# A change to a kernel

A Trainium2 kernel in raw Bass. Each change is traced through the code before it is run; then its result is given, and at the end why.

## The inputs

From the reference program:

~~~python
D_MODEL = 1024
BATCH = 1
SEQ = 512
DEPTH = 2
N_MEM = 256
N_MIXERS = 2
N_A = (DEPTH + 1) // 2
N_B = DEPTH // 2
MIX_WIDTH = D_MODEL
MEM_HEADS = 4
MEM_HEAD_DIM = MIX_WIDTH // 4 // MEM_HEADS
MEM_WIDTH = MEM_HEADS * MEM_HEAD_DIM
MIXER_WIDTH = MIX_WIDTH - MEM_WIDTH
GLA_HEADS = 4
GLA_DV = MIXER_WIDTH // GLA_HEADS
GLA_DK = GLA_DV // 2
GLA_HK = GLA_HEADS * GLA_DK
GLA_GATE_RANK = 16
GLA_GATE_TAU = 16.0
GLA_CHUNK = 64
GLA_IN = 2 * GLA_HK + MIXER_WIDTH + GLA_GATE_RANK + MEM_WIDTH + MIX_WIDTH
DIL_GROUPS = ((128, 1), (512, 4), (2048, 16))
DIL_HEADS = 6
DIL_HEAD_DIM = MIXER_WIDTH // DIL_HEADS
DIL_IN = len(DIL_GROUPS) * 3 * MIXER_WIDTH + MEM_WIDTH + MIX_WIDTH
ROPE_THETA = 500000.0
ROPE_DIM = DIL_HEAD_DIM // 4
NORM_EPS = 1e-6
GRID_W = 64
CTX_LEN = 256
HEAD_DIM = 64
ROPE_THETA_2 = 10000.0
Q_BLOCK = 128
RMS_EPS = 1e-6
H_A = 8
NOPE_A = 64
ROPE_A = 32
V_A = 64
Q_LORA = 384
KV_LORA = 256
H_B = 8
KV_B = 2
G_B = H_B // KV_B
H_C = 16
WIN_R = 8
WIN_C = 16
def setup_inputs(seed=0):
    out = dict(first_inputs(seed))
    for name, value in second_inputs(seed + 1).items():
        if name != "x":
            out[name + "_2"] = value
    return out
def setup_inputs(seed=0):
    import zlib
    import numpy as np
    out = dict(_drawn_inputs(seed))
    spreads = {}
    factors = {'mem_norm_w': 8.0,
     'gla_norm_w': 3.603,
     'norm_mix_2': 3.303,
     'mla_q_norm_2': 8.0,
     'mla_kv_norm_2': 3.005,
     'gqa_q_norm_2': 8.0,
     'gqa_k_norm_2': 7.578,
     'na_rpb_2': 6.588,
     'moe_b_rg_2': 5.02,
     'moe_b_re_2': 5.18}
    for name, (base, spread) in spreads.items():
        noise = np.random.default_rng([zlib.crc32(name.encode()), seed]).standard_normal(out[name].shape)
        drawn = base * np.exp(spread * noise) if base else spread * noise
        out[name] = __import__('jax').numpy.asarray(drawn.astype(out[name].dtype))
    for name, factor in factors.items():
        out[name] = (out[name] * factor).astype(out[name].dtype)
    return out
~~~

## The kernel

This version passes the check below. Parts that the changes do not touch are left out, as marked.

~~~python
from contextlib import ExitStack
import numpy as np
import concourse.bass as bass
from concourse import mybir
F32 = mybir.dt.float32
U32 = mybir.dt.uint32
ALU = mybir.AluOpType
ACT = mybir.ActivationFunctionType
AX = mybir.AxisListType.X
P = 128
D = 1024
KT = D // P
# ... lines 13 to 27 left out
class Marks:
    def __init__(self, counter, stage):
        self.counter, self.stage, self.sem, self.count = counter, stage, counter.sem, 0
    def up(self, key=None):
        s = self.counter
        s.count += 1
        self.count = s.count
        if key is not None:
            assert (self.stage, key) not in s.marks, (self.stage, s.name, key)
            s.marks[self.stage, key] = s.count
        return s.sem, s.unit
    def at(self, key):
        s = self.counter
        return s.sem, (1 if s.board.plan is None else s.board.plan[s.name][self.stage, key]) * s.unit
# ... lines 42 to 47 left out
    def sig(self, full, unit=1):
        if full not in self.views:
            stage, _, name = full.rpartition(".")
            if name not in self.counters:
                self.counters[name] = Signal(self, name, unit)
            assert self.counters[name].unit == unit, full
            self.views[full] = Marks(self.counters[name], stage)
        return self.views[full]
# ... lines 56 to 59 left out
def shape_constants():
# ... lines 61 to 63 left out
    c["ident"] = np.eye(P, dtype=np.float32)
# ... lines 65 to 74 left out
    half = 16
    inv = np.float32(500000.0) ** (-np.arange(half, dtype=np.float32) / np.float32(half))
# ... lines 77 to 90 left out
    cb, sb = axial(64)
# ... lines 92 to 115 left out
def build(nc, A, out, plan):
    ctx = ExitStack()
    with ctx:
        board = Board(nc, ctx, plan)
        sig, dma = board.sig, board.dma
        T, S, V, G, Q = nc.tensor, nc.scalar, nc.vector, nc.gpsimd, nc.sync
        named = {}
        def sb(stack, name, shape, dt=F32):
            named[name] = named.get(name, -1) + 1
            name = f"{name}_{named[name]}" if named[name] else name
            return stack.enter_context(nc.sbuf_tensor(name, shape, dt))
# ... lines 127 to 131 left out
        ident = sb(ctx, "ident", [P, P])
# ... lines 133 to 135 left out
        hrow = [hrows[:, n, :] for n in range(2)]
        eps_c = sb(ctx, "eps_c", [P, 1])
        cv = sb(ctx, "cv", [P, KT, 2])
        mods = nc.dram_tensor("mods", [2, 2, 6 * D], F32, kind="Internal").ap()
# ... lines 140 to 156 left out
        def mm_acc(out_ap, pairs):
            n = len(pairs)
            for j, (a, b) in enumerate(pairs):
# ... lines 160 to 170 left out
        def setup():
# ... lines 172 to 176 left out
            Q.dma_start(ident[:], A["c_ident"]).then_inc(*const_in.up("ident"))
# ... lines 178 to 191 left out
        class FirstNorm:
# ... lines 193 to 230 left out
            def tensor(self):
                for j in range(len(self.tiles)):
                    T.wait_ge(*f_rows.at((self.name, j)))
                    for g in range(2):
                        if j >= 2:
                            T.wait_ge(*(f_copied_s if g else f_copied_v).at((self.name, j - 2)))
                        for k in range(4):
                            ins = T.transpose(PS[:, self.banks[j % 2][g], k * P:(k + 1) * P],
                                              self.rows[j][:, (4 * g + k) * P:(4 * g + k + 1) * P], ident[:])
                        ins.then_inc(*f_turned.up((self.name, j, g)))
        lat_norm = FirstNorm("x", [X[:, CT + n, :] for n in range(LT)], gn0, [hrow[n % 2] for n in range(LT)], hT,
# ... lines 242 to 245 left out
        class Attention:
# ... lines 247 to 261 left out
            def groups(self, u):
                nb = u["n"] // P
                by_v = (lambda i: i == 1 and nb < 7) if self.v_copies is None else self.v_copies
                return [(i, g0, min(4, nb - g0), by_v(i)) for i, g0 in enumerate(range(0, nb, 4))]
# ... lines 266 to 273 left out
            def dve_score(self, u, x):
                src, w, st = self.src(u, x), self.Pr[x % self.n_p], self.stat[x % 4]
                V.wait_ge(*self.scores.at((self.name, x)))
                if u["bias"]:
# ... lines 278 to 280 left out
                    for k, (o, a, m) in enumerate(parts):
# ... lines 282 to 299 left out
            def pe_turn(self, u, x):
# ... lines 301 to 303 left out
                for i, g0, m, by_v in gs:
# ... lines 305 to 308 left out
                    for j in range(m):
                        ins = T.transpose(PS[:, self.pt_banks[i], j * P:(j + 1) * P],
                                          w[:, (g0 + j) * P:(g0 + j + 1) * P], ident[:])
# ... lines 312 to 344 left out
        def spread(first, last, steps):
            return [(first + k * (last - first + 1) // len(steps), f) for k, f in enumerate(steps)]
        def unit_order(items, per_item, steps, turn_first):
            total = items * per_item
            order = [[f for _, f in steps(0)]]
            later = [(at + (j - 1) * per_item, f) for j in range(1, items) for at, f in steps(j)]
            for x in range(-3, total):
                here = [("score", x + 3)] if x + 3 < total else []
                if 0 <= x + 1 < total:
                    here.append(("turn", x + 1))
# ... lines 355 to 358 left out
                order.append(here + [f for at, f in later if at == x])
            return order
# ... lines 361 to 370 left out
        def load_mem_w(layer, w_in, q_off, i):
            wkv = A["w_memkv"][layer]
            for j, (w, c) in enumerate(((w_in, q_off + P * i), (wkv, P * i), (wkv, P * i + 256))):
                Q.dma_start(mem_w(i)[j][:, :, 0, :], w_cols(w, c, P)).then_inc(
                    *w_mem_got[i].up(layer if j == 2 else None))
        def memory_attention(layer, more_loads):
            name = f"memory{layer}"
            UNITS = 2 * LT
            with ExitStack() as st:
# ... lines 380 to 394 left out
                order = [("project", 0), ("score", 0), ("score", 1), ("project", 1)]
                for x in range(UNITS):
                    order.append(("turn", x))
                    if x + 2 < UNITS:
                        order.append(("score", x + 2))
                    if x:
                        order.append(("values", x - 1))
                order.append(("values", UNITS - 1))
                def tensor():
                    for what, x in order:
# ... lines 405 to 419 left out
                        elif what == "score":
# ... lines 421 to 430 left out
                        elif what == "turn":
# ... lines 432 to 434 left out
                            for j in range(4):
                                ins = T.transpose(PS[:, T_BANK, j * P:(j + 1) * P],
                                                  Pr[x % 3][:, j // 2, j % 2 * P:(j % 2 + 1) * P], ident[:])
# ... lines 438 to 447 left out
                def scalar():
                    for what, x in order:
# ... lines 450 to 452 left out
                        elif what == "score":
# ... lines 454 to 461 left out
                        elif what == "turn":
# ... lines 463 to 466 left out
                def vector():
                    for what, x in order:
# ... lines 469 to 473 left out
                        elif what == "score":
# ... lines 475 to 482 left out
                        elif what == "turn":
# ... lines 484 to 505 left out
        def gate_project_norm(name, w_out, wg, tiles, last=None):
            nt = LT
            with ExitStack() as st:
# ... lines 509 to 523 left out
                def sync():
# ... lines 525 to 529 left out
                    else:
                        Q.dma_start(gains[0][:], bcast(A["final_norm_w"], D)).then_inc(*gains_in.up())
                        Q.dma_start(gains[1][:], bcast(mods[0, 0, D:2 * D], D)).then_inc(*gains_in.up())
                        Q.dma_start(gains[2][:], bcast(mods[0, 0, 0:D], D)).then_inc(*gains_in.up())
# ... lines 534 to 536 left out
                        Q.dma_start(cg[1], bcast(mods[0, 1, D:2 * D], D)).then_inc(*gains_in.up())
                        Q.dma_start(cg[2], bcast(mods[0, 1, 0:D], D)).then_inc(*gains_in.up(name))
                def turn(i):
                    n = tiles[i]
                    T.wait_ge(*gated.at((name, nt + n)))
                    for g in range(2):
                        if i:
                            T.wait_ge(*(copied_s if g else copied_v).at((name, i - 1)))
                        for k in range(4):
                            ins = T.transpose(PS[:, g, k * P:(k + 1) * P],
                                              OT[:, CT + n, (4 * g + k) * P:(4 * g + k + 1) * P], ident[:])
                        ins.then_inc(*turned.up((name, i, g)))
                def turn_normed(i):
                    T.wait_ge(*normed.at((name, i)))
                    for g in range(2):
                        if i:
                            T.wait_ge(*(n_copied_s if g else n_copied_v).at((name, i - 1)))
                        for k in range(4):
                            ins = T.transpose(PS[:, 2 + g, k * P:(k + 1) * P],
                                              hrow[i % 2][:, (4 * g + k) * P:(4 * g + k + 1) * P], ident[:])
                        ins.then_inc(*n_turned.up((name, i, g)))
                def turn_context(t):
                    T.wait_ge(*normed.at((name, "ctx", t)))
                    for g in range(2):
                        T.wait_ge(*((n_copied_s if g else n_copied_v).at((name, "ctx", 0)) if t else
                                    (copied_s if g else copied_v).at((name, nt - 1))))
                        for k in range(4):
                            ins = T.transpose(PS[:, g, k * P:(k + 1) * P],
                                              c_rows[:, t, (4 * g + k) * P:(4 * g + k + 1) * P], ident[:])
# ... lines 566 to 569 left out
                def tensor():
                    for x, (c, n) in enumerate(gates):
# ... lines 572 to 577 left out
                    turn(0)
                    turn(1)
                    T.wait_ge(*wo_got.at(name))
                    for i, n in enumerate(tiles):
# ... lines 582 to 588 left out
                        if i + 2 < nt:
                            turn(i + 2)
# ... lines 591 to 596 left out
                def root(i, src, a, z, up, junk):
                    for j, rows_ in enumerate(src):
# ... lines 599 to 613 left out
                def scalar():
                    for x, (c, n) in enumerate(gates):
# ... lines 616 to 624 left out
                    for i, n in enumerate(tiles):
# ... lines 626 to 660 left out
                def vector():
                    for x, (c, n) in enumerate(gates):
# ... lines 663 to 675 left out
                    for i, n in enumerate(tiles):
# ... lines 677 to 689 left out
                        h = hrow[i % 2]
# ... lines 691 to 711 left out
                return dict(turn=turn_rest,
                            lat=[n_copied_v.at((name, nt - 2)), n_copied_s.at((name, nt - 2))],
                            all=[n_copied_v.at((name, nt - 1)), n_copied_s.at((name, nt - 1))],
                            bank=lambda b: added.at((name, b)), projected=out_mm.at((name, nt - 1, 1)),
                            copied=[n_copied_v.at((name, "ctx", 1)), n_copied_s.at((name, "ctx", 1))])
        w_a = A["w_in_a"][0]
        def gla():
            DK, DV, NCH, H = 96, 192, SEQ // 64, 4
            with ExitStack() as st:
# ... lines 721 to 741 left out
                v_got, u_got, l_got, decay = sig("gla.v_s"), sig("gla_u"), sig("gla_l"), sig("gla_decay")
# ... lines 743 to 777 left out
                def tensor():
                    T.wait_ge(*const_in.at("ident"))
# ... lines 780 to 787 left out
                    for h in range(H):
# ... lines 789 to 807 left out
                        for n in range(LT):
                            ins = T.transpose(PS[:, 6, n * DK:(n + 1) * DK], gko[:, n * P:(n + 1) * P],
                                              ident[0:DK, 0:DK])
# ... lines 811 to 816 left out
                        T.wait_ge(*v_got.at(h))
# ... lines 818 to 830 left out
                def scalar():
# ... lines 832 to 838 left out
                    for h in range(H):
# ... lines 840 to 851 left out
                        for j in range(2):
                            S.copy(vv[:, 2 * j:2 * j + 2, :],
                                   PS[:, 3 + j, 0:2 * DV].rearrange("p (a b) -> p a b", a=2)).then_inc(
                                *v_got.up(h if j else None))
# ... lines 856 to 933 left out
        with ExitStack() as sg_:
            wg = gate_weights(sg_)
            memory_attention(0, lambda: load_gates("out0", wg, w_a, 1808))
            gate_project_norm("out0", A["w_out"][0], wg, list(range(LT)))
        def dilated():
            H, AW = 6, 256
            BLK, NC = AW // P, 6 * D // AW
            with ExitStack() as st:
# ... lines 942 to 944 left out
                qk2 = [[sb(st, f"qk{m}{g}", [P, 2, SEQ]) for g in range(3)] for m in range(2)]
                qk = [[[qk2[m][g][:, j, :] for j in range(2)] for g in range(3)] for m in range(2)]
                vg = [[sb(st, f"vg{m}{g}", [P, LT, P]) for g in range(3)] for m in range(2)]
                rt = sb(st, "rt", [32, 2, SEQ])
                SHARED = (7, 5)
# ... lines 950 to 963 stand in the diff
                    q_k, v_g = qk[h % 2], vg[h % 2]
                    for n in range(LT):
                        lo = max(n - 1, 0)
                        ranges = [(0, lo, n + 1), (1, 0, n + 1), (2, 0, n + 1)]
                        mcol = [(2 - (n + 1 - lo)) * P, (2 + LT - n - 1) * P, (2 + 2 * LT - n - 1) * P]
                        blocks = [(g, b) for g, a, z in ranges for b in range(a, z)]
                        def scores(o, n=n, blocks=blocks, q_k=q_k):
                            return [(o[:, x * P:(x + 1) * P], q_k[g][0][:, n * P:(n + 1) * P],
                                     q_k[g][1][:, b * P:(b + 1) * P]) for x, (g, b) in enumerate(blocks)]
                        def bias(src, dst, ranges=ranges, mcol=mcol):
                            at_, parts = 0, []
                            for (g, a, z), mc in zip(ranges, mcol):
                                wd = (z - a) * P
                                parts.append((dst[:, at_:at_ + wd], src[:, at_:at_ + wd], mask[:, mc:mc + wd]))
                                at_ += wd
# ... lines 979 to 982 left out
                def steps(h):
                    first = []
                    for g in range(3):
                        first += [("qk", (h, g, 0)), ("qk", (h, g, 1)), ("rope", (h, g))]
                    return spread(-3, 0, first) + spread(0, 1, [("v", (h, g)) for g in range(3)])
                order = []
                for x, here in enumerate(unit_order(H, LT, steps, False)):
# ... lines 990 to 996 stand in the diff
                        if lengthy[k] and beside:
# ... lines 998 to 1011 stand in the diff
                    Q.dma_start(mask[:], A["c_dil_mask"]).then_inc(*const.up())
                    Q.dma_start(cosT[:], A["c_dil_cos"]).then_inc(*const.up())
                    Q.dma_start(sinT[:], A["c_dil_sin"]).then_inc(*const.up("all"))
                    Q.wait_ge(*zeroed.last())
                    for k in range(2):
                        load_ada(k, 0)
                    for what, a in order:
                        if what == "rope":
                            h, g = a
                            Q.wait_ge(*qk_got.at((h, g, 1)))
# ... lines 1022 to 1028 left out
                                Q.wait_ge(*v_mm.at((h, g)))
                            if h + 1 < H:
                                load_dil_w(h + 1, g)
                            elif g < 2:
                                load_mem_w(1, w_b, 6912, g)
                        elif what == "ada" and a + 1 < NC:
# ... lines 1035 to 1044 stand in the diff
                        what, a = f
                        if what == "qk":
                            h, g, j = a
                            T.wait_ge(*w_got[g].at((h, g)))
                            mm_acc(bank_of(f), [(wq[g][:, k, j, :], hT[:, k, 0:SEQ]) for k in range(KT)]).then_inc(
                                *qk_mm.up(a))
                        elif what == "v":
                            h, g = a
                            bank = bank_of(f)
                            for n in range(LT):
                                ins = mm_acc(bank[:, n * P:(n + 1) * P],
                                             [(hT[:, k, n * P:(n + 1) * P], wq[g][:, k, 2, :]) for k in range(KT)])
                            ins.then_inc(*v_mm.up(a))
                        elif what == "ada":
                            bank = bank_of(f)
                            if a == 0:
# ... lines 1061 to 1076 stand in the diff
                                    T.wait_ge(*roped.at((a // LT, g)))
                            at.pe_score(units[a], a)
                        elif what == "turn":
                            at.pe_turn(units[a], a)
                        elif what == "values":
                            if a % LT == 0:
                                T.wait_ge(*v_got.at((a // LT, 2)))
                            at.pe_values(units[a], a)
# ... lines 1085 to 1093 stand in the diff
                            S.wait_ge(*qk_mm.at(a))
                            if h >= 2:
                                S.wait_ge(*at.scores.at(("dilated", (h - 1) * LT - 1)))
                            S.copy(qk[h % 2][g][j], bank).then_inc(*qk_got.up(a))
                        elif what == "v":
                            h, g = a
                            S.wait_ge(*v_mm.at(a))
                            if h >= 2:
                                S.wait_ge(*at.valued.at(("dilated", (h - 1) * LT - 1)))
# ... lines 1103 to 1116 stand in the diff
                            at.act_turn(units[a], a)
                        elif what == "values":
                            at.act_values(units[a], a)
# ... lines 1120 to 1132 stand in the diff
                            V.wait_ge(*swapped.at(a))
                            V.tensor_tensor(rt[:], rt[:], sinT[:].unsqueeze(1).to_broadcast([32, 2, SEQ]),
                                            ALU.mult).then_inc(*rope_step.up())
                            V.tensor_tensor(x, x, cosT[:].unsqueeze(1).to_broadcast([32, 2, SEQ]),
                                            ALU.mult).then_inc(*rope_step.up())
                            V.wait_ge(*rope_step.last())
                            V.tensor_tensor(x, x, rt[:], ALU.add).then_inc(*roped.up(a))
                        elif what == "score":
                            at.dve_score(units[a], a)
                        elif what == "turn":
                            at.dve_turn(units[a], a)
                sync()
                Q.wait_ge(*row_out.last())
# ... lines 1146 to 1149 left out
        flat = mods.rearrange("k v (q n) -> (k v q) n", n=192)
        m_all, b_all = hrow[0][:, 0:192], hrow[1][:, 512:704]
        b_got, biased, mods_out = dma("ada_bias"), sig("mods.normed"), dma("mods.stored")
# ... lines 1153 to 1202 left out
        def mixer_ab():
            with ExitStack() as st:
# ... lines 1205 to 1228 left out
                with ExitStack() as sw:
# ... lines 1230 to 1244 left out
                    with nc.allow_non_contiguous_dma("norm weights as columns"):
# ... lines 1246 to 1249 left out
                        for half in range(2):
                            r = slice(64 * half, 64 * half + 64)
                            Q.dma_start(gains[r, 5:6], A["gqa_q_norm_2"][0].rearrange("(p a) -> p a", a=1)).then_inc(
                                *ab_in.up())
                            Q.dma_start(gains[r, 6:7], A["gqa_k_norm_2"][0].rearrange("(p a) -> p a", a=1)).then_inc(
                                *ab_in.up("all" if half else None))
# ... lines 1256 to 1275 left out
                    def bank(i):
                        return 4 + i % 4
                    def tensor():
                        def bank_free(i):
                            if i < 4:
                                T.wait_ge(*left["bank"](4 + i))
                            else:
                                T.wait_ge(*p_got.at(key_of[i - 4]))
                        def project(i):
# ... lines 1285 to 1287 left out
                            mm_acc(PS[r, bank(i), 0:z - a], [(wx[:, k, c0:c0 + m], hT[:, k, a:z])
                                                             for k in range(KT)]).then_inc(*p_mm.up((nm, s)))
                        def sums(s):
                            a, z = SPANS[s]
                            for g, (js, summer, width) in enumerate(groups):
# ... lines 1293 to 1299 left out
                        def value(i):
                            what, n = jobs_all[i]
                            bank_free(i)
                            if what == "vb":
                                mm_acc(PS[:, bank(i), 0:P], [(hT[:, k, n * P:(n + 1) * P], wx[:, k, 800:928])
                                                             for k in range(KT)]).then_inc(*p_mm.up(("vb", n)))
                            else:
                                T.wait_ge(*normed.at((1 if n >= 3 else 0, 1)))
                                mm_acc(PS[:, bank(i), :], [(ckv[k][:, n * P:(n + 1) * P], wv[:, k, :])
# ... lines 1309 to 1314 left out
                        left["turn"]()
# ... lines 1316 to 1336 left out
                    def scalar():
                        def copy(i):
                            S.wait_ge(*p_mm.at(key_of[i]))
                            what, f = jobs_all[i]
                            if what == "part":
                                (nm, dst, r, c0, m), s = f
                                a, z = SPANS[s]
                                out_, in_ = dst[r, a:z], PS[r, bank(i), 0:z - a]
                            elif what == "vb":
                                out_, in_ = vb[:, f, :], PS[:, bank(i), 0:P]
                            else:
                                out_, in_ = va[:, f, :], PS[:, bank(i), :]
                            S.copy(out_, in_).then_inc(*p_got.up(key_of[i]))
                        def squares(s):
                            a, z = SPANS[s]
                            S.wait_ge(*p_got.last())
                            for g, (js, _, _) in enumerate(groups):
# ... lines 1354 to 1358 left out
                        def rooted(s):
                            a, z = SPANS[s]
                            for g, (js, _, width) in enumerate(groups):
# ... lines 1362 to 1417 left out
                with ExitStack() as sh:
# ... lines 1419 to 1441 left out
                    def steps(p):
# ... lines 1443 to 1447 left out
                        return [[("gq", (p, 0))], [("gq", (p, 1))], both("sum", ()), [], both("grope", ()), []]
                    order = [f for part in steps(0) for f in part]
                    for x in range(UNITS):
                        p, n = divmod(x, NT)
                        order.append(("score", x))
                        if x:
                            order.append(("late", x - 1))
                        if p + 1 < PAIRS:
                            order += steps(p + 1)[n]
                        if n % 2 and x >= 3:
                            order.append(("values", (x - 3) // 2))
                        order.append(("turn", x))
                    order += [("late", UNITS - 1), ("values", UNITS // 2 - 1)]
                    shared = [f for f in order if f[0] in ("q", "k", "rope", "gq", "sum", "grope", "values")]
                    W_BANK = {f: 6 + i % 2 for i, f in enumerate(shared)}
                    before = dict(zip(shared[2:], shared))
                    read_out = {"q": q_got, "k": k_got, "rope": r_step, "gq": q_got, "sum": ln_got, "grope": r_step,
# ... lines 1465 to 1485 left out
                    def tensor():
                        last_copy = {}
                        for f in order:
# ... lines 1489 to 1516 left out
                            elif what == "sum":
# ... lines 1518 to 1525 left out
                            elif what == "score":
# ... lines 1527 to 1552 left out
                            elif what in ("turn", "late"):
                                for i, (bank, blocks, by_v) in enumerate(groups(a)):
# ... lines 1555 to 1557 left out
                                    if bank in last_copy:
                                        T.wait_ge(*(PT_v if by_v else PT_s).at(last_copy[bank]))
                                    last_copy[bank] = (a, i)
                                    for c, (hd, j) in enumerate(blocks):
                                        ins = T.transpose(PS[:, bank, c * P:(c + 1) * P], Pr[:, hd, j * P:(j + 1) * P],
                                                          ident[:])
                                    ins.then_inc(*turned.up((a, i)))
                            elif what == "values":
# ... lines 1566 to 1575 left out
                                for u in range(2):
                                    for hd in range(2):
                                        one = stat[(2 * a + u) % 4][:, 6 + hd:7 + hd]
                                        ins = T.matmul(W[64 * hd:64 * hd + 64, (2 + u) * P:(3 + u) * P],
                                                       one.to_broadcast([P, 64]), ident[:], start=True, stop=True)
                                ins.then_inc(*valued.up(a))
                    def turned_copied_s(x, i):
                        bank, blocks, by_v = groups(x)[i]
# ... lines 1584 to 1586 left out
                        S.copy(PT[x // 2 % 2][blocks[0][0]][:, 0:4, x % 2 * P:(x % 2 + 1) * P],
                               PS[:, bank, :].rearrange("p (b q) -> p b q", b=4)).then_inc(*PT_s.up((x, i)))
                    def scalar():
                        for f in order:
# ... lines 1591 to 1616 left out
                            elif what == "sum" and a[1] == 1:
                                p = a[0]
                                for s in range(2):
                                    S.wait_ge(*summed.at((p, s)))
                                    S.activation(sq[s][:], PS[:, W_BANK[("sum", (p, s))], 0:NSPAN], ACT.Ln, bias=eps_c[:],
# ... lines 1622 to 1625 left out
                            elif what == "score":
# ... lines 1627 to 1635 left out
                            elif what == "turn":
# ... lines 1637 to 1654 left out
                    def vector():
                        for f in order:
# ... lines 1657 to 1669 left out
                            elif what == "sum" and a[1] == 1:
# ... lines 1671 to 1683 left out
                            elif what == "score":
# ... lines 1685 to 1693 left out
                            elif what == "turn":
# ... lines 1695 to 1698 left out
                                bank, blocks, _ = groups(x)[i]
# ... lines 1700 to 1703 left out
                                for hd in range(2):
                                    V.tensor_copy(PT[x // 2 % 2][hd][:, j0:j0 + 2, x % 2 * P:(x % 2 + 1) * P],
                                                  PS[:, bank, 2 * hd * P:2 * (hd + 1) * P].rearrange("p (b q) -> p b q", b=2)
# ... lines 1707 to 1721 left out
        class bias_builder:
            def __init__(self, s, bias_t):
                self.half = NH * NR // 2
# ... lines 1725 to 1733 left out
            def sync(self):
                half = self.half
# ... lines 1736 to 1738 left out
                for j in range(2):
                    Q.dma_start(self.rp[0:half, j, 0:31], flat[j * half:(j + 1) * half, :]).then_inc(*self.b_in.up())
# ... lines 1741 to 1745 left out
            def tensor(self, a, z):
                half = self.half
                if a == 0:
                    T.wait_ge(*self.b_in.at("all"))
                    for j in range(2):
                        ins = T.transpose(PS[0:32, 4, j * half:(j + 1) * half], self.rp[0:half, j, :],
                                          ident[0:half, 0:half])
# ... lines 1753 to 1759 left out
            def scalar(self, a, z):
                if a < 0:
                    S.wait_ge(*self.b_mm.at("rT"))
                    S.copy(self.rT[0:32, :], PS[0:32, 4, 0:2 * self.half]).then_inc(*self.r_got.up("rT"))
# ... lines 1764 to 1778 left out
        def neighbours(bias_t, spare):
            E = NH // 2
            with ExitStack() as st:
# ... lines 1782 to 1795 left out
                q_got, k_got, v_got = sig("na.q_s"), sig("na.k_v"), sig("na.v_s")
# ... lines 1797 to 1808 left out
                order = [("q", 0), ("k", (0, 0)), ("k", (0, 1))]
                for x in range(UNITS):
                    order += [("score", x)] + ([("late", x - 1)] if x else []) + pieces(x) + [("turn", x)]
                order += [("late", UNITS - 1), ("values", UNITS // 2 - 1)]
                V_TILES = [(0, 2), (2, NT)]
                shared = [f for f in order if f[0] in ("q", "k", "v", "values")]
                W_BANK = {f: 6 + n % 2 for n, f in enumerate(shared)}
                before = dict(zip(shared[2:], shared))
                def bank_free(f):
                    if f in before:
                        what, key = before[f]
                        T.wait_ge(*{"q": q_got, "k": k_got, "v": v_got, "values": attended}[what].at(key))
# ... lines 1821 to 1830 left out
                def tensor():
                    for f in order:
# ... lines 1833 to 1853 left out
                        elif what == "score":
# ... lines 1855 to 1866 left out
                        elif what in ("turn", "late"):
                            for i, (bank, blocks, by_v) in list(enumerate(groups(a)))[slice(0, 2) if what == "turn" else slice(2, 3)]:
# ... lines 1869 to 1877 left out
                                for c, (hd, j) in enumerate(blocks):
                                    ins = T.transpose(PS[:, bank, c * P:(c + 1) * P], Pr[:, hd, j * P:(j + 1) * P], ident[:])
                                ins.then_inc(*turned.up((a, i)))
                        else:
                            e, r = divmod(a, 2)
                            x = 2 * a + 1
                            if r == 0:
                                T.wait_ge(*v_got.at((e, 1)))
# ... lines 1886 to 1894 left out
                            for u in range(2):
                                for hd in range(2):
                                    one = stat[(2 * a + u) % 4][:, 6 + hd:7 + hd]
                                    ins = T.matmul(W[64 * hd:64 * hd + 64, (2 + u) * P:(3 + u) * P],
                                                   one.to_broadcast([P, 64]), ident[:], start=True, stop=True)
                            ins.then_inc(*valued.up(a))
                def turned_copied_s(x, i):
                    bank, blocks, by_v = groups(x)[i]
# ... lines 1903 to 1905 left out
                    S.copy(PT[x // 2 % 2][blocks[0][0]][:, 0:4, x % 2 * P:(x % 2 + 1) * P],
                           PS[:, bank, :].rearrange("p (b q) -> p b q", b=4)).then_inc(*PT_s.up((x, i)))
                def scalar():
                    for f in order:
# ... lines 1910 to 1915 left out
                        elif what == "v":
# ... lines 1917 to 1921 left out
                            S.copy(vv[e % 2][:, lo:hi, :].rearrange("p a b -> p (a b)"),
                                   PS[:, W_BANK[f], 0:(hi - lo) * P]).then_inc(*v_got.up(a))
                        elif what == "score":
# ... lines 1925 to 1931 left out
                        elif what == "turn":
# ... lines 1933 to 1941 left out
                def vector():
                    for f in order:
# ... lines 1944 to 1951 left out
                        elif what == "score":
# ... lines 1953 to 1966 left out
                        elif what == "turn":
# ... lines 1968 to 1987 left out
        def project_and_mix(layer, w_out, tiles, turned_in=None):
# ... lines 1989 to 1994 left out
            with ExitStack() as st:
# ... lines 1996 to 2009 left out
                def load_w(w, e, n, up):
                    order = "a (p t) m -> p (a t) m" if w < 2 else "a (t p) m -> p (a t) m"
                    Q.dma_start(W[w][n][:], dram[w][bass.ds(e, 1)].rearrange(order, p=P)).then_inc(*up)
# ... lines 2013 to 2046 left out
                def sync():
                    for c in range(2):
                        Q.dma_start(wo[c][:], w_cols(w_out, 512 * c, 512)).then_inc(*w_got[c].up(name))
                    for who in who_all:
                        Q.dma_start(rg[who], bcast(mods[layer, who, 2 * D:3 * D], D)).then_inc(*g_got.up((name, who)))
                    for who in who_all:
                        Q.dma_start(ms[who], bcast(mods[layer, who, 3 * D:4 * D], D)).then_inc(*m_got.up())
                        Q.dma_start(mg[who], bcast(mods[layer, who, 4 * D:5 * D], D)).then_inc(*m_got.up())
# ... lines 2055 to 2069 left out
                    for n in range(n_t):
# ... lines 2071 to 2075 left out
                        Q.dma_start(h_dram[n * P:(n + 1) * P, :], hrow[n % 2][:]).then_inc(*stored[n % 2].up((name, n)))
                def turn(n):
                    for g in range(2):
                        if n:
                            T.wait_ge(*(copied_s if g else copied_v).at((name, n - 1)))
                        for k in range(4):
                            ins = T.transpose(PS[:, g, k * P:(k + 1) * P],
                                              OT[:, tiles[n], (4 * g + k) * P:(4 * g + k + 1) * P], ident[:])
                        ins.then_inc(*turned.up((name, n, g)))
                def turn_normed(n):
                    T.wait_ge(*normed.at((name, n)))
                    for g in range(2):
                        if n:
                            T.wait_ge(*(n_copied_s if g else n_copied_v).at((name, n - 1)))
                        for k in range(4):
                            ins = T.transpose(PS[:, 2 + g, k * P:(k + 1) * P],
                                              hrow[n % 2][:, (4 * g + k) * P:(4 * g + k + 1) * P], ident[:])
# ... lines 2093 to 2209 left out
                def keyed(key, method, *args):
                    V.wait_ge(*step.last())
                    return method(*args).then_inc(*step.up((L,) + key))
# ... lines 2213 to 2336 left out
                def load_gates():
                    for who in who_all:
                        Q.dma_start(g2[who], bcast(mods[layer, who, 5 * D:6 * D], D)).then_inc(*g2_in.up((L, who)))
                    if last:
                        Q.dma_start(mg[0], bcast(A["norm_final_2"], D)).then_inc(*m2_in.up(L))
                    else:
                        for who in who_all:
                            Q.dma_start(ms[who], bcast(mods[1, who, 0:D], D)).then_inc(*m2_in.up())
                            Q.dma_start(mg[who], bcast(mods[1, who, D:2 * D], D)).then_inc(*m2_in.up())
                        Q.dma_start(hrow[1][:], bcast(A["norm_mix_2"][1], D)).then_inc(*m2_in.up(L))
# ... lines 2347 to 2562 left out
                with ExitStack() as sc:
# ... lines 2564 to 2666 left out
                    def vector():
                        V.wait_ge(*m2_in.at(L))
                        V.wait_ge(*g2_in.at((L, len(who_all) - 1)))
                        if not last:
                            build.vector(-1, 0)
                            for who in who_all:
                                V.scalar_tensor_tensor(mg[who], mg[who], 1.0, hrow[1][:], ALU.add, ALU.mult).then_inc(
# ... lines 2674 to 2726 left out
~~~

## The check

Each version is built for the chip and then run in the instruction-level simulator with its race detector on. The run must end, and the outputs must be finite and agree with the reference within bounds. A version can fail by a data race, a semaphore race, a deadlock, NaN or inf, wrong values, a read of memory that it has not written, or a refusal by the build. The simulator fills memory that was never written with NaN and refuses most reads of bytes that still belong to an earlier tile.

## Change 1, to the kernel above

~~~diff
--- before.py
+++ after.py
@@ -950,14 +950,13 @@
                 at = Attention("dilated", st, 10 * P, 4, [[0, 1, 2]], [3, 4, 3], 6, P, v_copies=lambda i: i == 1)
                 wa = [OT[:, 0:CT, :].rearrange("p a (b c) -> p (a b) c", c=AW), hT[:, :, SEQ:ALLT]]
                 cz = sb(st, "cz", [P, KT, 32])
-                sel = sb(st, "sel", [P, 2])
-                parts4 = hrow[0][:, 0:2 * AW]
-                m_row = [hrow[1][0:2, j * 2 * AW:(j + 1) * 2 * AW] for j in range(1)]
+                HW = AW // 2
+                m_row = [hrow[0][:, j * HW:(j + 1) * HW] for j in range(2)]
                 const, w_got, wa_got = dma("dil.const"), dil_w_got, [dma("ada.w3"), dma("ada.w4")]
                 qk_mm, qk_got, swapped = sig("dil.q_mm"), sig("dil.q_s"), dma("dil.swapped")
                 rope_step, roped = sig("dil.rope_step"), sig("dil.rope_done")
                 v_mm, v_got = sig("dil.v_mm"), sig("dil.v_s")
-                ada_mm, ada_got, sum_mm, sum_got = sig("ada_mm"), sig("ada_parts"), sig("ada_sum_mm"), sig("ada_rows")
+                ada_mm, ada_got = sig("ada_mm"), sig("ada_rows")
                 c_wide, row_out = sig("ada_c"), dma("ada_row_out")
                 units = []
                 for h in range(H):
@@ -990,7 +989,7 @@
                     c = x - 4
                     beside = []
                     if c >= 0:
-                        beside = [("ada", c), ("sum", c)]
+                        beside = [("ada", c)]
                     lengthy = [f[0] not in ("turn", "rope") for f in here]
                     for k, f in enumerate(here):
                         order.append(f)
@@ -998,14 +997,19 @@
                             m = -(-len(beside) // sum(lengthy[k:]))
                             order += beside[:m]
                             del beside[:m]
-                shared = [f for f in order if f[0] in ("qk", "v", "ada", "sum")]
+                shared = [f for f in order if f[0] in ("qk", "v", "ada")]
                 place = {f: (SHARED[i % 2], shared[i - 2] if i >= 2 else None) for i, f in enumerate(shared)}
                 def bank_of(f):
                     bank, last_user = place[f]
                     if last_user is not None:
                         what, key = last_user
-                        T.wait_ge(*{"qk": qk_got, "v": v_got, "ada": ada_got, "sum": sum_got}[what].at(key))
+                        T.wait_ge(*{"qk": qk_got, "v": v_got, "ada": ada_got}[what].at(key))
                     return PS[:, bank, :]
+                taken = list(order)
+                for i, f in enumerate(taken):
+                    if f[0] == "turn" and ("score", f[1] + 2) in taken[:i]:
+                        at_ = taken.index(("score", f[1] + 2))
+                        taken.insert(at_, taken.pop(i))
                 def load_ada(k, c):
                     Q.dma_start(wa[k], w_cols(A["w_ada_2"][k], c * AW, AW)).then_inc(*wa_got[k].up((k, c)))
                 def sync():
@@ -1035,10 +1039,12 @@
                             Q.wait_ge(*ada_mm.at(a))
                             for k in range(2):
                                 load_ada(k, a + 1)
-                        elif what == "sum":
-                            Q.wait_ge(*sum_got.at(a))
-                            Q.dma_start(mods[:, :, a * AW:(a + 1) * AW].rearrange("k v n -> v k n"),
-                                        m_row[0].rearrange("v (k n) -> v k n", k=2)).then_inc(*row_out.up(a))
+                        if what == "ada":
+                            Q.wait_ge(*ada_got.at(a))
+                            for j in range(4):
+                                k, lo = j // 2, a * AW + j % 2 * HW
+                                Q.dma_start(mods[k, :, lo:lo + HW], m_row[a % 2][32 * j:32 * j + 2, :]).then_inc(
+                                    *row_out.up(a if j == 3 else None))
                 def tensor():
                     T.wait_ge(*const.at("all"))
                     for f in order:
@@ -1061,16 +1067,12 @@
                                 T.wait_ge(*c_wide.at("cz"))
                             for k in range(2):
                                 T.wait_ge(*wa_got[k].at((k, a)))
-                                for half in range(2):
-                                    for j in range(4):
-                                        ins = T.matmul(bank[32 * j:32 * j + 32, k * AW:(k + 1) * AW],
-                                                       cz[:, 4 * half + j, :], wa[k][:, 4 * half + j, :],
-                                                       start=half == 0, stop=half == 1)
+                            for t in range(KT):
+                                for j in range(4):
+                                    ins = T.matmul(bank[32 * j:32 * j + 32, 0:HW], cz[:, t, :],
+                                                   wa[j // 2][:, t, j % 2 * HW:(j % 2 + 1) * HW],
+                                                   start=t == 0, stop=t == KT - 1)
                             ins.then_inc(*ada_mm.up(a))
-                        elif what == "sum":
-                            bank = bank_of(f)
-                            T.wait_ge(*ada_got.at(a))
-                            T.matmul(bank[0:2, :], sel[:], parts4, start=True, stop=True).then_inc(*sum_mm.up(a))
                         elif what == "score":
                             if a % LT == 0:
                                 for g in range(3):
@@ -1085,9 +1087,9 @@
                 def scalar():
                     S.wait_ge(*c_in.at("c"))
                     S.activation(cv[:], cv[:], ACT.Silu).then_inc(*c_silu.up("c"))
-                    for f in order:
+                    for f in taken:
                         what, a = f
-                        if what in ("qk", "v", "ada", "sum"):
+                        if what in ("qk", "v", "ada"):
                             bank = PS[:, place[f][0], :]
                         if what == "qk":
                             h, g, j = a
@@ -1103,14 +1105,9 @@
                             S.copy(vg[h % 2][g][:].rearrange("p a b -> p (a b)"), bank).then_inc(*v_got.up(a))
                         elif what == "ada":
                             S.wait_ge(*ada_mm.at(a))
-                            if a:
-                                S.wait_ge(*sum_mm.at(a - 1))
-                            S.copy(parts4, bank).then_inc(*ada_got.up(a))
-                        elif what == "sum":
-                            S.wait_ge(*sum_mm.at(a))
-                            if a:
-                                S.wait_ge(*row_out.at(a - 1))
-                            S.copy(m_row[0], bank[0:2, :]).then_inc(*sum_got.up(a))
+                            if a >= 2:
+                                S.wait_ge(*row_out.at(a - 2))
+                            S.copy(m_row[a % 2], bank[:, 0:HW]).then_inc(*ada_got.up(a))
                         elif what == "score":
                             at.act_score(units[a], a)
                         elif what == "turn":
@@ -1120,13 +1117,10 @@
                 def vector():
                     V.wait_ge(*const.at("all"))
                     V.memset(cz[:], 0.0).then_inc(*c_wide.up())
-                    for j in range(4):
-                        V.tensor_copy(sel[32 * j:32 * j + 32, :], ident[32 * j:32 * j + 32, 32 * j:32 * j + 2]).then_inc(
-                            *c_wide.up())
                     V.wait_ge(*c_wide.last())
                     V.wait_ge(*c_silu.at("c"))
                     V.tensor_copy(cz[:, :, 0:2], cv[:]).then_inc(*c_wide.up("cz"))
-                    for what, a in order:
+                    for what, a in taken:
                         if what == "rope":
                             h, g = a
                             x = qk2[h % 2][g][0:32, :, :]
~~~

### Trace

1. The hunks, in the diff's order.
- Setup: `sel`, `parts4` and the signals `sum_mm`, `sum_got` go. `m_row` becomes two full-height slices, `hrow[0][:, 0:128]` and `hrow[0][:, 128:256]`. `ada_got` takes the counter `ada_rows`.
- Order: `beside` holds only `("ada", c)`. `shared` loses "sum", so the alternation over banks 7 and 5 shifts. A second list, `taken`, moves `turn` a ahead of `score` a+2.
- Sync: each "ada" item waits `ada_got.at(a)` and issues four DMAs to `mods` on `row_out`.
- Tensor: 32 matmuls into columns 0:128 of one bank, over four partition groups. The sum matmul goes.
- Scalar: follows `taken`; copies `bank[:, 0:HW]` to `m_row[a % 2]`, waiting `row_out.at(a - 2)`.
- Vector: no `sel` copies; follows `taken`.

2. Shapes and legality. AW=256, HW=128, NC=24. The stationary operand `cz[:, t, :]` is [128, 32] and the moving operand is [128, 128], so the output is 32 rows by 128 columns at partitions 0, 32, 64 or 96. Each lies in one 2 KiB bank. `S.copy` reads [128, 128] of PSUM and writes fp32 SBUF [128, 128]. All 128 rows were written, 32 per group, so nothing unwritten is read.

3. Do the four interleaved accumulation groups clear each other? `start=t == 0` clears bits for j=0..3 in turn, in the same bank. The Trainium skill's PSUM page states that the clear covers the bank on the quadrants that the matmul writes, and that groups in different quadrants are independent. Each j owns one quadrant, so t=1..7 accumulate correctly.

4. Values. j=0,1 take `wa[0]` halves 0 and 1; j=2,3 take `wa[1]`. Sync uses `k, lo = j // 2, a * AW + j % 2 * HW` and rows `32 * j:32 * j + 2`, which are the columns v=0,1 of `cz`. For a=23, lo is 5888 and 6016, ending at 6144 = 6*D. Both sides are [2, 128]. The sum over t=0..7 is the full contraction, so `sel` is no longer needed. `cz` still gets its memset, then `V.wait_ge(*c_wide.last())`, then the copy with key "cz".

5. All ada items placed? Order index 0 is `steps(0)`, index i is unit step i-4, and c=i-4. Index 27 gives c=23. With one item, m is 1 at the first lengthy entry. The omitted lines add the values entries; the final placement leans on one of them at the tail, as the old list did.

6. Is `taken` well formed? The pop at i and the insert at a lower index keep the length, and later positions are untouched. `order` for unit step x reads score(x+3), ada(x), turn(x+1). `taken` reads turn(x+1), score(x+3), ada(x). Turns 22 and 23 have no score 24 or 25 and stay.

7. Could this cycle? Take x=5. S and V stand at turn(6). T must first issue score(8) and ada(5). Score(8) reuses banks 0 to 2 after score(7), which S and V have at the previous step, ahead of turn(6). Its `roped` wait for head 2 needs ropes from steps 1 to 4, also earlier in `taken`. Ada(5) needs the shared user two places back, whose scalar copy is earlier, and `wa_got` for (k,5).

8. That load is issued by sync at ada(4), after `ada_mm.at(4)` and before its new `ada_got.at(4)` wait. Ada(4) on S precedes turn(6). Scalar's wait at ada(5), `row_out.at(3)`, needs DMAs issued at sync's ada(3). No cycle appears in the printed lines; the bodies of the attention methods are left out.

9. Waits that went with the removed blocks. The old scalar "sum" copy waited `row_out.at(a - 1)` before producing `sum_got` a, and sync issued row DMA a only after `sum_got.at(a)`. Thus only one row DMA was in flight on `row_out`. The PSUM bank reuse moves from `sum_got` to `ada_got`, which now marks the only reader, so that part is covered.

10. Who orders row DMAs a and a+1 now? For a=0, sync waits `ada_got.at(0)` and issues four DMAs, taking the planned count to 4*16=64. Scalar at a=1 does not enter `if a >= 2:`, and copies `m_row[1]` with no row wait. Sync then passes `ada_got.at(1)` and issues four more DMAs, to 128. Nothing between them waits on `row_out`.

11. Scalar at a=2 waits `row_out.at(0)`, that is value 64. Can increments of row 1 meet it? Eight DMAs count on one semaphore. The skill's DMA page says that engines finish independently, that completion is not FIFO per issuing engine, and that two DMAs in flight on one semaphore can let a wait pass before the earlier one has landed. On HWDGE, with two rows as the slowest dimension, k is at most 2, so at least 14 of each 16 increments come at once. Counted together, row 0 at 60 plus row 1's early 14s passes 64.

12. Does another line close it? Sync reaches the row 1 DMAs on `ada_got.at(1)`, which does not depend on scalar's ada(2) wait. So row 1's increments are unordered with that wait. Splitting by parity applies to `m_row` only; `row_out` is one `dma("ada_row_out")`. A middle trip, a=10, waits 64*9=576 while row 9 may carry the count to 640. The last, a=23, waits 64*22=1408 with row 22 in flight. The fault holds on every trip from a=2.

13. The final `Q.wait_ge(*row_out.last())` needs all 24*64=1536 and is sound.

14. Ranking. Arithmetic, banks and the reordered lists hold up in the printed code. The fault met first should be the `row_out` wait at a=2, which increments of two different row transfers can satisfy. The forecast is a semaphore race.

Verdict before the run: it fails with a semaphore race (chance of passing: 14 in 100).

### Result

The version failed with a semaphore race.

~~~text
SemaphoreRace: Activation (I-4525) waits for semaphore $180 s_ada_row_out >= 64, which can be met by SP (I-1680) (incremented it to 16), SP (I-1681) (incremented it to 32), SP (I-1682) (incremented it to 48), SP (I-1683) (incremented it to 64) and also by SP (I-1700) (incremented it to 80), SP (I-1701) (incremented it to 96), SP (I-1702) (incremented it to 112), SP (I-1703) (incremented it to 128): on hardware the wait may pass after either.
~~~

## Trying a fix

Steps 10 to 12 found this fault: the Activation wait I-4525 for `s_ada_row_out` >= 64 is `row_out.at(0)` at a=2, I-1680 to I-1683 are row 0, and I-1700 to I-1703 are row 1. A repair must order row a's issue after row a-1's landing; sync, which issues both, can.

~~~diff
--- before.py
+++ after.py
@@ -1042,4 +1042,6 @@
                         if what == "ada":
                             Q.wait_ge(*ada_got.at(a))
+                            if a:
+                                Q.wait_ge(*row_out.at(a - 1))
                             for j in range(4):
                                 k, lo = j // 2, a * AW + j % 2 * HW
~~~

Sync now issues row a only after the count 64*a, so the increments of row a-1 are ordered after those that scalar's `row_out.at(a - 2)` counts. Row a-1 was issued earlier and its transfers wait for nothing further, so no cycle is added. No semaphore or buffer is added. The remaining risk is a fault hidden behind this one, most likely in the `taken` order and the left-out attention bodies; that is judged the smaller chance. Chance of passing: 85 in 100.

The patched version passed the check.

The run confirms that the added wait on `row_out.at(a - 1)` ends the semaphore race and that the feared hidden fault in the `taken` order did not show in the simulator; the patched version was not run on a chip. The patch cures the fault. It gives up having two rows' transfers in flight at once, and sync's later loads queue behind the wait. One `row_out` semaphore per parity, matching `m_row`, would be another repair, not run here: row a is issued after scalar's wait for row a-2, so its increments come after that wait. The order that the try said a repair must give is therefore one way and not the only one.

## Why change 1 failed

A wait that counts DMA increments is safe from an increment it did not count only when that increment is ordered after the wait or after the counted ones; the Trainium skill's DMA page gives the hardware reason. Before the change, scalar's `row_out.at(a - 1)` wait ahead of `sum_got` supplied that order.

The trace in hindsight. The forecast was right, and steps 10 to 12 decided it. Recounted, 576 and 640 at a=10, 1408 at a=23 and the final 1536 hold. Steps 7 and 8 on deadlock rested partly on left-out attention bodies, and step 5 on left-out lines of `unit_order`; the patched version, which keeps both orders, supports them in simulation. Its pass also agrees with steps 3 and 4 on the sums and columns.

To carry over. When a single row buffer becomes two and the wait before refilling it moves from a-1 to a-2, check whether the DMAs of both rows still share one completion semaphore. If they do, look for what orders the increments that a wait does not count after that wait or after the increments that it counts; a wait for row a-1 in the issuing queue before row a is one such order.
